# A change to a kernel

A Trainium2 kernel in raw Bass. Each change is traced through the code before it is run; then its result is given, and at the end why.

## The inputs

From the reference program:

~~~python
D_MODEL = 1024
BATCH = 1
SEQ = 256
DEPTH = 1
MIX_WIDTH = D_MODEL
S5_WIDTH = D_MODEL // 4
S5_GROUP_DIM = 16
S5_GROUPS = S5_WIDTH // S5_GROUP_DIM
S5_STATE = 64
SSD_INNER = MIX_WIDTH - S5_WIDTH
SSD_HEAD_DIM = 64
SSD_HEADS = SSD_INNER // SSD_HEAD_DIM
SSD_GROUPS = 4
SSD_HPG = SSD_HEADS // SSD_GROUPS
SSD_STATE = 128
SSD_CONV = 4
SSD_CHUNK = 128
SSD_CONV_DIM = SSD_INNER + 2 * SSD_GROUPS * SSD_STATE
IN_COLS = S5_WIDTH + SSD_INNER + SSD_CONV_DIM + SSD_HEADS
MEM_LEN = 256
XA_HEADS = 4
XA_HEAD_DIM = D_MODEL // XA_HEADS
D_FF = 256 * ((8 * D_MODEL // 3 + 255) // 256)
FFN_CONV = 3
NORM_EPS = 1e-6
DEPTH_2 = 2
N_MIXERS = 3
ROPE_THETA = 500000.0
BLOCK = 128
NEG_INF = -1e30
SWA_HEADS = 16
SWA_KV_HEADS = 4
SWA_HEAD_DIM = D_MODEL // SWA_HEADS
SWA_GROUP = SWA_HEADS // SWA_KV_HEADS
SWA_WINDOW = 128
SWA_ROT = SWA_HEAD_DIM // 4
RWKV_HEAD_DIM = 64
RWKV_HEADS = D_MODEL // RWKV_HEAD_DIM
RWKV_DECAY_LORA = 64
RWKV_A_LORA = 64
RWKV_GATE_LORA = 160
def setup_inputs(seed=0):
    out = dict(first_inputs(seed))
    for name, value in second_inputs(seed + 1).items():
        if name != "x":
            out[name + "_2"] = value
    return out
def setup_inputs(seed=0):
    import zlib
    import numpy as np
    out = dict(_drawn_inputs(seed))
    spreads = {}
    factors = {'s5_lambda_re': 200.0,
     's5_lambda_im': 3.067,
     's5_log_dt': 3.193,
     's5_b_re': 4.183,
     's5_b_im': 4.206,
     's5_c_re': 4.318,
     's5_c_im': 4.279,
     'ssd_conv_b': 3.603,
     'ssd_d': 4.634,
     'ssd_norm_w': 2.705,
     'xa_norm_w': 8.0,
     'mem_norm_w': 8.0,
     'ffn_norm_w': 3.228,
     'ffn_conv_b': 8.0,
     'swa_q_gain_2': 7.111,
     'swa_k_gain_2': 7.47,
     'swa_sinks_2': 8.0,
     'rwkv_w1_2': 4.171,
     'rwkv_w2_2': 4.148,
     'rwkv_lnx_b_2': 24.393,
     'ffn_conv_b_2': 3.328,
     'rwkv_lnx_w_2': 3.202}
    for name, (base, spread) in spreads.items():
        noise = np.random.default_rng([zlib.crc32(name.encode()), seed]).standard_normal(out[name].shape)
        drawn = base * np.exp(spread * noise) if base else spread * noise
        out[name] = __import__('jax').numpy.asarray(drawn.astype(out[name].dtype))
    for name, factor in factors.items():
        out[name] = (out[name] * factor).astype(out[name].dtype)
    return out
~~~

## The kernel

This version passes the check below. Parts that the changes do not touch are left out, as marked.

~~~python
import math
from contextlib import ExitStack
import concourse.bass as bass
import numpy as np
from concourse import mybir
D = 1024
T = 256
P = 128
TT = T // P
KB = D // P
S5_W, S5_TILES = 256, 8
INNER, HEADS, GROUPS = 768, 12, 4
HPG = HEADS // GROUPS
# ... lines 14 to 17 left out
SWA_H, SWA_KV, HD = 16, 4, 64
HALF_ROT = 8
# ... lines 20 to 24 left out
CHUNKS = [("w_in", 6), ("xa_k", 2), ("xa_v", 2), ("w_out", 2), ("xa_q", 2), ("xa_o", 2),
          ("up0", 11), ("down0", 6), ("qkv", 3), ("swa_o", 2), ("up1", 11), ("down1", 6),
          ("rw_r", 2), ("rw_k", 2), ("rw_v", 2), ("lora1", 1), ("lora2", 1), ("rw_o", 2),
          ("up2", 11), ("down2", 6)]
FIRST_CHUNK, _n = {}, 0
for _name, _count in CHUNKS:
    FIRST_CHUNK[_name] = _n
# ... lines 32 to 35 left out
STEPS = [(0, 0), (1, 0), (0, 1), (1, 1)]
HALVES = (0, 1)
SIDE = (slice(0, HD), slice(HD, P))
KEYS_AT = {(0, 4): (0, 0), (0, 5): (0, 1), (2, 0): (1, 0), (2, 1): (1, 1)}
def then_norm(name, first, norm):
    return [(name + "_a", first), (f"tx_{norm}_a", 2), (name + "_b", 4 - first), (f"tx_{norm}_b", 2)]
def tile_group(name, tt, c):
    first = 2 if name[:4] == "down" or name == "qkv" else 3
    if name == "rw_o":
        return (G["rw_o_c"], G["rw_o_b"])[c] if tt == 0 else G["rw_o_a"] + c
    at = (3 if name == "qkv" else 2) * tt + c
    return G[name + "_a"] + at if at < first else G[name + "_b"] + at - first
def norm_group(norm, tt):
    return G[f"tx_{norm}_" + "ab"[1 - tt if norm == "ffn2" else tt]]
def key_products(j, src, half_pair):
    half = half_pair // 2
    return [(f"ab{j}{src}{half}{pp}", 1, "pair") for pp in range(2)]
def levels_of(j, lv):
    out = []
    for h in HALVES:
# ... lines 56 to 61 stand in the diff
def core_pieces(j, lv):
    out = []
    if lv < 4:
        out += [key_products(j, 1, lv // 2 * 2)[lv % 2]]
    if j and (lv < 5 or STEPS[j - 1][1] == 0):
        out += tail_groups(j - 1, TAIL_AT[lv])
    if (j, lv) in KEYS_AT:
        out += [("bk%d%d" % KEYS_AT[j, lv], 1, "pair")]
    if lv >= 4 and j + 1 < len(STEPS):
        out += key_products(j + 1, 0, 2 * (lv - 4))
    if (j, lv) in GATE_AT:
        out += [("gate%d" % GATE_AT[j, lv], 1, "pair")]
    return out
def _groups():
# ... lines 76 to 90 left out
    for j in range(len(STEPS)):
        for lv in range(LEVELS):
            out += levels_of(j, lv)
            out += core_pieces(j, lv)
        out += [(f"tf{j}{h}", 1, "pair") for h in HALVES]
    for piece in ("xs", "u1", "x2", "u2", "ys"):
        out += tail_groups(3, piece)
# ... lines 98 to 115 stand in the diff
            for b in banks:
                users[b] = len(bank_of)
            bank_of.append(banks[0])
    return first, bank_of, earlier, read_at
G, BANK_OF, EARLIER, READ_AT = place_groups()
def chunk_last_group():
    last = {}
    def put(name, ends):
        for i, e in enumerate(ends):
            last[FIRST_CHUNK[name] + i] = e
# ... lines 126 to 129 left out
    for name, n in (("w_out", 2), ("xa_o", 2), ("swa_o", 2), ("rw_o", 2), ("qkv", 3)):
        put(name, [tile_group(name, 0 if name == "rw_o" else 1, c) for c in range(n)])
    for i in range(3):
        put(f"up{i}", [G[f"up{i}"] + 2 * c + 1 for c in range(11)])
        put(f"down{i}", [None] * 5 + [tile_group(f"down{i}", 1, 1)])
    put("lora1", [G["lora1"] + 1])
# ... lines 136 to 142 stand in the diff
        ("fcw0", 3 * FB), ("fcb0", FB), ("fcw1", 6 * FB), ("fcb1", 2 * FB),
        ("fcw2", 6 * FB), ("fcb2", 2 * FB),
        ("mu", 48), ("w0", 16), ("a0", 16), ("k_k", 8), ("k_a", 8), ("r_k", 8)]
# ... lines 146 to 177 left out
    for fb in range(KB):
# ... lines 179 to 220 left out
def lay_out(i):
# ... lines 222 to 225 left out
    heads = pair_order()
# ... lines 227 to 294 left out
NORMS = ["mix", "mem", "xa", "ffn0", "final", "swa", "ffn1", "rw", "ffn2"]
# ... lines 296 to 299 left out
def build(nc, io):
    ctx = ExitStack()
    with ctx:
        def sb(name, n, dt=F32):
            return ctx.enter_context(nc.sbuf_tensor(name, [P, n], dt))
        def sem(name):
            return ctx.enter_context(nc.semaphore(name))
# ... lines 307 to 323 left out
        bank = [bank_pair[i // 2][:, 512 * (i % 2):512 * (i % 2) + 512] for i in range(BANKS)]
# ... lines 325 to 340 left out
        def row(name, n, k=0):
            return rows[:, ROW[name] + k:ROW[name] + k + n]
        ident = c_("ident", P)
        psum_full = sem("psum_full")
        bank_read = [sem(f"bank{i}_read") for i in range(BANKS)]
        chunk_in = [sem(f"chunk_in{i}") for i in range(RING)]
        def bank_sem(n):
            return bank_read[BANK_OF[n]]
        def when_read(n):
            return bank_read[READ_AT[n][0]], READ_AT[n][1]
# ... lines 351 to 368 left out
        act_ready = sem("act_ready")
        qk_sums = sem("qk_sums")
        sw_max = sem("sw_max")
        masks_made = sem("masks_made")
        cum_done = sem("cum_done")
        y_centred = sem("y_centred")
        y_normalised = sem("y_normalised")
        s5_dt = sem("s5_dt")
        s5_mag = sem("s5_mag")
        s5_trig = sem("s5_trig")
        xc_tanh = sem("xc_tanh")
        xc_tap = sem("xc_tap")
# ... lines 381 to 439 left out
        def b_(n, width=512):
            return bank[BANK_OF[n]][:, 0:width]
        def pair_(n):
# ... lines 443 to 448 stand in the diff
            0, 2048, 2048, CONVB * T, 1536, 768, 768, 4 * 384, 1024, 768, 1024)
        uT, E, s5t, y5T, s5b, s5c, cw, yT = carve(15104, 512, 4096, 4608, 512, 512, 512, 512, 1536)
        y5g = thA
# ... lines 452 to 489 left out
        r_AR5 = [arena[:, 4096 + 4096 * d:8192 + 4096 * d].rearrange("p (k i a t) -> p k i a t", k=KB, i=TT, a=2)
# ... lines 491 to 493 left out
        r_vt = r_v.rearrange("p (t d) -> p t d", t=TT)
        r_yt = r_y.rearrange("p (t d) -> p t d", t=TT)
# ... lines 496 to 503 left out
        S = [[slot[14][:, 1024:1536], slot[14][:, 1536:2048]], [r_low, S_last[:, :]]]
        quads = lambda ap: ap.rearrange("p (b k c) -> p b k c", b=2, k=4)
        lent = ring.rearrange("p s (i n) -> p s i n", i=2)
        LA = [[lent[:, 0, 0], lent[:, 0, 1]], [slot[12], slot[13]]]
        LB = [[lent[:, 1, 0], lent[:, 1, 1]], [hflat, xflat]]
        heads = lambda ap: ap.rearrange("p (k a t) -> p k a t", k=8, a=2)
# ... lines 510 to 516 stand in the diff
        gn_sq = slot[2]
        r_oT = three(slot[3])
        ss = tiny(4 * len(NORMS))
        rstd = tiny(2 * len(NORMS))
        mhalf = tiny(1)
        s_lr, s_dt, s_lrdt, s_th, s_k, s_r, s_abs, s_mag, s_sin, s_cos = [tiny(8) for _ in range(10)]
        s_abr, s_abi, s_den, s_fr, s_fi, s_t1, s_t2, s_pr, s_pi, s_nsin = [tiny(8) for _ in range(10)]
        s_qr, s_qi = tiny(8), tiny(8)
        dxb, dtm, dte, dts, da, eacs, dec = [tiny(24) for _ in range(7)]
# ... lines 526 to 538 left out
        def w(name, i=0):
            return ring[:, (FIRST_CHUNK[name] + i) % RING, :]
        block = ctx.enter_context(nc.Block())
        @block.sync
        def _(sync):
            sync.wait_ge(in_x, 16)
            for n in range(N_CHUNKS):
                if n == FIRST_CHUNK["rw_o"]:
                    sync.wait_ge(psum_full, G["ab2011"] + 1)
                    sync.dma_start(gate_w, io["wall"][FIRST_CHUNK["lora2"], :, 2 * D:4 * D]).then_inc(in_gate, 16)
# ... lines 549 to 551 left out
                if n >= RING:
                    before = n - RING
                    if n in LENT:
                        sync.wait_ge(psum_full, LENT[n] + 1)
# ... lines 556 to 563 left out
        def _(act):
# ... lines 565 to 571 left out
            for loaded, dst, src in ((in_x, x, io["x_tok"].rearrange("p (t d) -> p t d", t=TT)),
# ... lines 573 to 576 left out
                act.dma_start(dst, src).then_inc(loaded, 16)
            def square(k, tt, c, src, junk):
                n = 4 * k + 2 * tt + c
                at = slice(512 * c, 512 * c + 512)
                A(junk[:, at], src[:, tt, at], ACT.Square, scale=1 / 32, accum_out=ss[:, n:n + 1]).then_inc(sumsq, 1)
# ... lines 582 to 621 left out
            A(uT, b_(G["u"]), ACT.Copy).then_inc(bank_sem(G["u"]), 1)
# ... lines 623 to 636 left out
            for i in range(4):
                n = G["xa_k"] + i
                act.wait_ge(psum_full, n + 1)
                A(kT[:, 2 * i:2 * i + 2, :], b3(n, 2, T), ACT.Copy).then_inc(bank_sem(n), 1)
            for i in range(4):
# ... lines 642 to 644 left out
                A(v_xa[:, tt, c * 512:c * 512 + 512], b_(n), ACT.Copy).then_inc(bank_sem(n), 1)
            for i in range(2):
                act.wait_ge(psum_full, G["cb"] + i + 1)
                A(cb[:, i * 512:i * 512 + 512], b_(G["cb"] + i), ACT.Copy).then_inc(bank_sem(G["cb"] + i), 1)
            for q in range(3):
# ... lines 650 to 652 left out
                A(out, b_(n).rearrange("p (f t c) -> p f t c", f=2, t=TT), ACT.Copy).then_inc(bank_sem(n), 1)
            act.wait_ge(psum_full, G["b_tok"] + 1)
            A(btok, b_(G["b_tok"]), ACT.Copy).then_inc(bank_sem(G["b_tok"]), 1)
# ... lines 656 to 658 left out
            for q in range(2):
                n = G["state"] + q
                act.wait_ge(psum_full, n + 1)
                A(prevT[:, 384 * q:384 * q + 384], b_(n, 384), ACT.Copy).then_inc(bank_sem(n), 1)
# ... lines 663 to 677 left out
            for i in range(4):
                n = G["xa_q"] + i
                act.wait_ge(psum_full, n + 1)
                A(qT[:, 2 * i:2 * i + 2, :], b3(n, 2, T), ACT.Copy).then_inc(bank_sem(n), 1)
# ... lines 682 to 689 left out
            for h in range(XA_H):
                n = G[f"xa_t{h}"]
                act.wait_ge(psum_full, n + 1)
                A(pT_xa[:, (h % 2) * 512:(h % 2) * 512 + 512], b_(n), ACT.Copy).then_inc(bank_sem(n), 1)
                n = G[f"xa_ov{h}"]
                act.wait_ge(psum_full, n + 1)
                A(oT[:, 2 * h:2 * h + 2, :], b3(n, 2, T), ACT.Copy).then_inc(bank_sem(n), 1)
# ... lines 697 to 730 left out
            for tt in range(TT):
                for c in range(3):
                    n = tile_group("qkv", tt, c)
                    act.wait_ge(psum_full, n + 1)
                    A(qkv[:, tt, c * 512:c * 512 + 512], b_(n), ACT.Copy).then_inc(bank_sem(n), 1)
# ... lines 736 to 740 left out
            for q in range(4):
                n = G["q_tr"] + q
                act.wait_ge(psum_full, n + 1)
                A(w_qT[:, 2 * q:2 * q + 2, :], b3(n, 2, T), ACT.Copy).then_inc(bank_sem(n), 1)
            act.wait_ge(psum_full, G["k_tr"] + 1)
            A(w_kT, b3(G["k_tr"], 2, T), ACT.Copy).then_inc(bank_sem(G["k_tr"]), 1)
# ... lines 747 to 755 left out
            def window_out(q):
                for i in range(4):
# ... lines 758 to 760 left out
                    A(w_pT[:, (h % 4) * 512:][:, :512], b_(n), ACT.Copy).then_inc(bank_sem(n), 1)
                n = G[f"sw_ov{q}"]
                act.wait_ge(psum_full, n + 1)
                A(w_oT[:, 2 * q:2 * q + 2, :], b3(n, 2, T), ACT.Copy).then_inc(bank_sem(n), 1)
# ... lines 765 to 776 left out
            for i in range(4):
                n = G["rw_r"] + i
                act.wait_ge(psum_full, n + 1)
                A(r_rT3[:, 2 * i:2 * i + 2, :], b3(n, 2, T), ACT.Copy).then_inc(bank_sem(n), 1)
            for i in range(4):
                n = G["rw_k"] + i
                act.wait_ge(psum_full, n + 1)
                A(r_kT3[:, 2 * i:2 * i + 2, :], b3(n, 2, T), ACT.Copy).then_inc(rw_k_copied, 1)
                act.wait_ge(*when_read(n))
                A(three(kk_sq)[:, 2 * i:2 * i + 2, :], r_kk3[:, 2 * i:2 * i + 2, :], ACT.Square).then_inc(kk_square, 1)
            for i in range(4):
# ... lines 788 to 790 left out
                A(r_vt[:, tt, c * 512:c * 512 + 512], b_(n), ACT.Copy).then_inc(bank_sem(n), 1)
# ... lines 792 to 794 left out
            A(r_low[:, T:2 * T], b_(n)[:, T:2 * T], ACT.Copy).then_inc(bank_sem(n), 1)
# ... lines 796 to 829 left out
            def evict_pair(dst, n):
                act.wait_ge(psum_full, n + 1)
                A(dst, quads_(n), ACT.Copy).then_inc(bank_sem(n), 1)
            def level(j, lv):
                for h in HALVES:
                    evict_pair(Yb[h], G[f"yl{j}{lv}{h}"])
                    if lv:
# ... lines 837 to 851 stand in the diff
                    act.wait_ge(psum_full, n + 1)
                    A(r_oT[:, 4 * q:4 * q + 4, tt * P:(tt + 1) * P], b3(n, 4, P), ACT.Copy).then_inc(bank_sem(n), 1)
            for j in range(len(STEPS)):
                for lv in range(LEVELS):
# ... lines 856 to 858 left out
                    if (j, lv) in KEYS_AT:
# ... lines 860 to 863 left out
                        A(out, pair_(n).rearrange("p a (k c) -> p a k c", k=4), ACT.Copy).then_inc(bank_sem(n), 1)
                    if (j, lv) in GATE_AT:
# ... lines 866 to 868 left out
                        A(gate_t[:, tt * D:(tt + 1) * D].rearrange("p (b n) -> p b n", b=2), pair_(n), ACT.Copy).then_inc(bank_sem(n), 1)
                for h in HALVES:
                    evict_pair(Tf[h], G[f"tf{j}{h}"])
            for tt in (1, 0):
                act.wait_ge(y_centred, 2 - tt)
                A(gn_sq[:, tt * D:(tt + 1) * D], r_yt[:, tt, :], ACT.Square).then_inc(gn_square, 1)
                if tt == 1:
                    for piece in ("xs", "u1", "x2", "u2"):
                        tail(3, piece)
# ... lines 878 to 888 left out
        def _(pe):
            mm = nc.tensor.matmul
# ... lines 891 to 922 left out
            def features_after_norm(k, norm, name, xT):
                wc = chunk(name)
                order = (1, 0) if norm == "ffn2" else (0, 1)
# ... lines 926 to 995 left out
            mm(b_(n)[:, 24:48], lhsT=c_("ones", P), rhs=da, start=True, stop=True).then_inc(psum_full, 1)
# ... lines 997 to 1037 left out
            for tt in range(TT):
                for g in range(GROUPS):
# ... lines 1040 to 1042 left out
                    mm(b_(n, 384), lhsT=c_("ones", P), rhs=triD[:, (g % 2) * 384:][:, :384], start=True, stop=True).then_inc(psum_full, 1)
# ... lines 1044 to 1067 left out
            for tt in range(TT):
                for c in range(2):
# ... lines 1070 to 1072 left out
                    for kb in range(KB):
                        src = y5T3[:, kb] if kb < 2 else yT[:, kb - 2]
# ... lines 1075 to 1254 left out
            def tile_of(j):
                d, order = STEPS[j]
                return order if d == 0 else 1 - order
# ... lines 1258 to 1268 left out
            def four_tiles(n, stationary, moving):
                q = quads_(n)
                for k in range(4):
                    for swap in (0, 1):
                        for r in (0, 1):
                            ins = mm(q[SIDE[r ^ swap], r, k], lhsT=stationary(r, swap, k), rhs=moving(r, swap, k),
                                     start=True, stop=True, tile_position=(HD * r, HD * (r ^ swap)))
                ins.then_inc(psum_full, 1)
            def unit(r, swap, k):
                return ident[SIDE[r], SIDE[r]]
            def blocks(ap):
                return lambda r, swap, k: ap[SIDE[r], r ^ swap, k]
            def level(j, lv):
                for h in HALVES:
# ... lines 1283 to 1286 left out
                    else:
                        for pp in range(2):
                            pe.wait_ge(*when_read(G[f"ab{j}0{h}{pp}"]))
                    L = heads(LA[STEPS[j][0]][h])
                    four_tiles(n, lambda r, swap, k: L[SIDE[r], 4 * swap + k, 0, SIDE[r ^ swap]], blocks(Tc[h]) if lv else unit)
# ... lines 1292 to 1295 left out
                for h in HALVES:
                    n = G[f"tl{j}{lv}{h}"]
                    free(n)
                    pe.wait_ge(*when_read(G[f"yl{j}{lv}{h}"]))
# ... lines 1300 to 1328 stand in the diff
                    for swap in (0, 1):
                        r, hl = e ^ swap, 4 * swap + 2 * (k % 2) + k // 2
                        ins = mm(pair_(n)[SIDE[e], swap, (hl % 4) * HD:(hl % 4 + 1) * HD], lhsT=Tf[h][SIDE[r], e, k],
# ... lines 1332 to 1365 stand in the diff
                free(n)
                for i in range(2):
                    pe.wait_ge(*when_read(G[f"bk{j}{i}"]))
                for f4 in range(4):
                    for s in range(2):
                        fb, hl = 4 * h + f4, 2 * f4 + s
                        out = b_(n)[SIDE[s], f4 * HD:(f4 + 1) * HD]
                        mm(out, lhsT=r_bk[:, (2 * fb + s) * HD:][:, :HD], rhs=Ub[h][:, hl * HD:(hl + 1) * HD],
                           start=True, stop=False, tile_position=(0, HD * s))
                        ins = mm(out, lhsT=r_bk[:, D + (2 * fb + s) * HD:][:, :HD],
                                 rhs=r_vt[:, tile, (2 * fb + s) * HD:][:, :HD], start=False, stop=True,
                                 tile_position=(0, HD * s))
                ins.then_inc(psum_full, 1)
            def tokens_of_keys(j, i):
                n, d, tile = G[f"bk{j}{i}"], STEPS[j][0], tile_of(j)
                free(n)
                for a in range(2):
                    for q in range(4):
                        ins = nc.tensor.transpose(pair_(n)[:, a, q * P:(q + 1) * P],
                                                  (r_bh3, r_kh3)[a][d][:, 4 * i + q, tile * P:(tile + 1) * P], ident)
                ins.then_inc(psum_full, 1)
            def gate(tt):
# ... lines 1388 to 1391 left out
                for c in range(2):
                    mm(pair_(n)[:, c, :], lhsT=r_sg[:, tt * P:(tt + 1) * P], rhs=gate_w[:, c * 512:][:, :512],
                       start=True, stop=False)
                    ins = mm(pair_(n)[:, c, :], lhsT=r_sg[0:32, T + tt * P:][:, :P], rhs=gate_w[0:32, D + c * 512:][:, :512],
                             start=False, stop=True)
                ins.then_inc(psum_full, 1)
            for h in HALVES:
                for pp in range(2):
                    products(0, 0, h, pp)
            for j in range(len(STEPS)):
                for lv in range(LEVELS):
# ... lines 1403 to 1417 stand in the diff
                        tokens_of_keys(*KEYS_AT[j, lv])
                    if lv >= 4 and j + 1 < len(STEPS):
                        for pp in range(2):
                            products(j + 1, 0, lv - 4, pp)
                    if (j, lv) in GATE_AT:
                        gate(GATE_AT[j, lv])
                for h in HALVES:
                    n = G[f"tf{j}{h}"]
# ... lines 1426 to 1441 stand in the diff
                    transposes(G[f"tx_y{tt}"] + q, [r_yt[:, tt, (4 * q + f) * P:][:, :P] for f in range(4)])
                for q in range(2):
                    pe.wait_ge(*when_read(G[f"tx_y{tt}"] + q))
                for c in range(2):
                    if tt == 0 and c == 1:
                        norm_transposes(8, 1, norm_group("ffn2", 1), xn)
                    tokens(tile_group("rw_o", tt, c), chunk("rw_o", c), 0, 512, r_oT, tt)
            ffn(2, 8, None)
        @block.vector
        def _(dve):
# ... lines 1452 to 1457 left out
            V = nc.vector
            tt_ = V.tensor_tensor
            ts_ = V.tensor_scalar
            stt = V.scalar_tensor_tensor
# ... lines 1462 to 1464 left out
            def normalise(k, tt, src, out):
                dve.wait_ge(rstd_ready, RSTD_AT[k, tt])
                ts_(out[:, tt, :], src[:, tt, :], rstd[:, 2 * k + tt:2 * k + tt + 1], None, ALU.mult).then_inc(normed, 1)
# ... lines 1468 to 1472 left out
            def residual(name, tt):
                for c in range(2):
                    n = tile_group(name, tt, c)
                    dve.wait_ge(psum_full, n + 1)
                    part = x[:, tt, c * 512:(c + 1) * 512]
                    tt_(part, part, b_(n), ALU.add).then_inc(bank_sem(n), 1)
# ... lines 1479 to 1494 left out
            V.memset(hT_flat[:, :], 0.0).then_inc(constants_made, 1)
# ... lines 1496 to 1555 left out
            def xc_silu(i):
                dve.wait_ge(xc_tanh, i + 1)
                part = xc[:, 2 * i:2 * i + 2, :]
# ... lines 1559 to 1614 left out
            V.tensor_copy(acs, b_(n, 48)).then_inc(bank_sem(n), 1)
# ... lines 1616 to 1644 left out
            for tt in range(TT):
# ... lines 1646 to 1660 left out
                def lmul(g):
                    dve.wait_ge(lc_exp, GROUPS * tt + g + 1)
                    part = Lc[:, g * 384:(g + 1) * 384].rearrange("p (h l) -> p h l", h=HPG)
                    dve.wait_ge(*when_read(G["cb"] + tt))
                    tt_(part, part, tiled(cb[:, tt * 512 + g * P:][:, :P], HPG), ALU.mult).then_inc(lc_ready, 1)
# ... lines 1666 to 1674 left out
                for q in range(2):
                    n = G[f"diag{tt}"] + q
                    dve.wait_ge(psum_full, n + 1)
                    part = y_t[:, tt, 384 * q:384 * (q + 1)]
                    tt_(part, part, b_(n, 384), ALU.add).then_inc(bank_sem(n), 1)
# ... lines 1680 to 1683 left out
            for q in range(2):
# ... lines 1685 to 1688 left out
                part = y_t[:, 1, 384 * q:384 * (q + 1)]
# ... lines 1690 to 1707 left out
            for h in range(XA_H):
# ... lines 1709 to 1711 left out
                for tt in range(TT):
                    part = p_xa[:, h * 512 + tt * T:][:, :T]
# ... lines 1714 to 1716 left out
            def ffn(i):
                nb_ = FB if i == 0 else 2 * FB
                shifts = [(1, 1), (2, 0)] if i == 0 else [(1, 0), (-1, 2)]
                def taps(n, acc, first_fb):
                    for m, (s, tap) in enumerate(shifts):
                        for j in range(2):
                            fb = first_fb + j
                            out = acc[:, j * T + s:(j + 1) * T] if s > 0 else acc[:, j * T:(j + 1) * T + s]
                            src = b_(n)[:, j * T:(j + 1) * T - s] if s > 0 else b_(n)[:, j * T - s:(j + 1) * T]
# ... lines 1726 to 1731 left out
                def finish(c):
# ... lines 1733 to 1738 left out
                    if i == 0:
# ... lines 1740 to 1743 left out
                        V.tensor_copy(mx[:, 0:1], mhalf).then_inc(act_ready, 1)
# ... lines 1745 to 1767 left out
            for tt in range(TT):
                dve.wait_ge(qk_square, tt + 1)
                V.tensor_reduce(qss[:, 20 * tt:20 * tt + 20], h64b(w_sq), AX, ALU.add).then_inc(qk_sums, 1)
                dve.wait_ge(qk_sums, tt + 1)
                part = qss[:, 20 * tt:20 * tt + 20]
# ... lines 1773 to 1775 left out
            for tt in range(TT):
# ... lines 1777 to 1780 left out
                x1, x2 = qk[:, :, 0:HALF_ROT], qk[:, :, HALF_ROT:2 * HALF_ROT]
# ... lines 1782 to 1788 left out
                tt_(x2, t[2], t[3], ALU.add).then_inc(roped, 1)
# ... lines 1790 to 1803 left out
            def window_p(q):
                for i in range(4):
# ... lines 1806 to 1810 left out
                    for tt in range(TT):
                        part = w_p[:, (h % 8) * 512 + tt * T:][:, :T]
# ... lines 1813 to 1857 left out
            for q in range(4):
                n = G["kk_bc"] + q
                dve.wait_ge(psum_full, n + 1)
                part = r_kk3[:, 2 * q:2 * q + 2, :]
                tt_(part, part, b3(n, 2, T), ALU.mult).then_inc(bank_sem(n), 1)
# ... lines 1863 to 1865 left out
            def rw_prepare(d):
# ... lines 1867 to 1869 left out
                for fb in range(KB):
                    keep, src, out = c_(f"keep{d}", T), hf3[:, fb, :], xn3[:, fb, :]
                    if d:
                        keep, src, out = keep[:, ::-1], src[:, ::-1], out[:, ::-1]
# ... lines 1874 to 1905 left out
                for h in HALVES:
                    plain, swap = slice(8 * h, 8 * h + 4), slice(8 * h + 4, 8 * h + 8)
                    step(tt_(both[:, plain, 0, :], tiled_(r_kk)[:, plain], tiled_(hflat)[:, plain], ALU.mult))
                    ins = tt_(sides(both[:, swap, 0, :]), sides(tiled_(r_kk)[:, swap])[:, :, ::-1],
                              sides(tiled_(hflat)[:, swap])[:, :, ::-1], ALU.mult)
# ... lines 1911 to 1913 left out
                if d == 0:
                    V.tensor_copy(r_bon, b_(n, 32)).then_inc(bank_sem(n), 1)
# ... lines 1916 to 1919 left out
            for r in (0, 1):
                step(V.tensor_copy(id64[SIDE[r], :], ident[SIDE[r], SIDE[r]]))
# ... lines 1922 to 1924 left out
            def products(j, src, half, pp):
                d = STEPS[j][0]
                n = G[f"ab{j}{src}{half}{pp}"]
                dve.wait_ge(psum_full, n + 1)
                dst = (LA, LB)[src][d][half][:, 1024 * pp:1024 * pp + 1024].rearrange("p (s i c) -> p s i c", s=2, i=2)
                mask = masks[:, MSK_DIR * d + 256 * pp:][:, :256].unsqueeze(1).unsqueeze(1).to_broadcast([P, 2, 2, 256])
                V.copy_predicated(dst, mask, pair_(n).rearrange("p s (i c) -> p s i c", i=2)).then_inc(bank_sem(n), 1)
            def level(j, lv):
                m0 = MSK_DIR * STEPS[j][0] + 512 + HD * lv
                mask = masks[:, m0:m0 + HD].unsqueeze(1).unsqueeze(1).to_broadcast([P, 2, 4, HD])
                for h in HALVES:
                    n = G[f"tl{j}{lv}{h}"]
                    dve.wait_ge(psum_full, n + 1)
# ... lines 1938 to 1952 stand in the diff
                dve.wait_ge(e_state, d + 1)
                S4 = S[d][h].rearrange("p (k s c) -> p k s c", k=4, s=2)
                for s in range(2):
                    ins = tt_(S4[SIDE[s], :, s, :], b3(n, 4, HD)[SIDE[s]],
                              spread(r_fac[SIDE[s], 8 * d + 4 * h:8 * d + 4 * h + 4], HD), ALU.mult)
                ins.then_inc(bank_sem(n), 1)
            def bonus_terms(tt):
                at = slice(tt * D, (tt + 1) * D)
                gate_, bonus_ = gate_t[:, at], bonus_t[:, at]
                h16 = lambda ap: ap.rearrange("p (h c) -> p h c", c=HD)
                for h in HALVES:
                    dve.wait_ge(*when_read(G[f"ss1{h}"]))
                dve.wait_ge(*when_read(G["bonus1"]))
                do(tt_(h16(bonus_), h16(r_vt[:, tt, :]), spread(r_bon[:, 16 * tt:16 * tt + 16], HD), ALU.mult))
                dve.wait_ge(in_lnx, 32)
                do(tt_(bonus_, bonus_, lnx[:, D:2 * D], ALU.add))
                dve.wait_ge(*when_read(G[f"gate{tt}"]))
                step(tt_(bonus_, bonus_, gate_, ALU.mult))
                step(tt_(gate_, gate_, lnx[:, 0:D], ALU.mult))
# ... lines 1972 to 1979 stand in the diff
                sum_, mean, var = gn_s[:, part], gn_m[:, part], gn_q[:, part]
                do(V.tensor_reduce(sum_, y16, AX, ALU.add))
                do(ts_(mean, sum_, 1 / HD, None, ALU.mult))
# ... lines 1983 to 1986 left out
                do(V.tensor_reduce(var, gn_sq[:, at].rearrange("p (h c) -> p h c", c=HD), AX, ALU.add))
# ... lines 1988 to 1991 left out
                do(tt_(r_yt[:, tt, :], r_yt[:, tt, :], gate_t[:, at], ALU.mult))
                tt_(r_yt[:, tt, :], r_yt[:, tt, :], bonus_t[:, at], ALU.add).then_inc(y_normalised, 1)
            dve.wait_ge(abkr_ready, 2)
            for d in range(2):
                for h in HALVES:
                    step(V.memset(S[d][h], 0.0))
            settle()
            dve.wait_ge(lent_zero, 2)
            for h in HALVES:
                for pp in range(2):
                    products(0, 0, h, pp)
            for j in range(len(STEPS)):
                for lv in range(LEVELS):
                    level(j, lv)
                    if lv < 4:
# ... lines 2007 to 2015 stand in the diff
                        if lv == 4 and j == 0:
                            dve.wait_ge(kept_zero, 2)
                        for pp in range(2):
# ... lines 2019 to 2026 stand in the diff
            for tt in range(TT):
                residual("down2", tt)
        @block.gpsimd
        def _(pool):
# ... lines 2031 to 2040 left out
            def inverse_root(out, src, n, count, eps, name):
                do(g.tensor_scalar(src, src, 1 / count, eps, ALU.mult, ALU.add))
                g.tensor_tensor(out, src, mhalf[0:src.shape[0]].to_broadcast([src.shape[0], n]), ALU.pow).then_inc(name, 1)
            def rms(k, tt):
                pool.wait_ge(sumsq, SUMSQ_AT[k, tt])
                n = 4 * k + 2 * tt
                do(g.tensor_scalar(ss[:, n:n + 1], ss[:, n:n + 1], EPS, ss[:, n + 1:n + 2], ALU.add, ALU.add))
                g.tensor_tensor(rstd[:, 2 * k + tt:][:, :1], ss[:, n:n + 1], mhalf, ALU.pow).then_inc(rstd_ready, 1)
# ... lines 2049 to 2084 left out
            for j in range(S5_TILES):
                pool.wait_ge(s5_scanned, j + 1)
                src = sgs[j % 2]
# ... lines 2088 to 2137 left out
~~~

## The check

Each version is built for the chip and then run in the instruction-level simulator with its race detector on. The run must end, and the outputs must be finite and agree with the reference within bounds. A version can fail by a data race, a semaphore race, a deadlock, NaN or inf, wrong values, a read of memory that it has not written, or a refusal by the build. The simulator fills memory that was never written with NaN and refuses most reads of bytes that still belong to an earlier tile.

## Change 1, to the kernel above

~~~diff
--- before.py
+++ after.py
@@ -56,6 +56,8 @@
         out += [(f"yl{j}{lv}{h}", 1, "pair")] + [(f"tt{j}{lv}{h}", 1, "pair")] * (lv > 0)
     return out + [(f"tl{j}{lv}{h}", 1, "pair") for h in HALVES]
 def tail_groups(j, piece):
+    if piece in ("xs", "x2", "ys"):
+        return [(f"{piece}{j}", 1, "pair3")]
     return [(f"{piece}{j}{h}", 1, "pair" if piece[0] == "u" else 6 + h) for h in HALVES]
 GATE_AT = {(3, 4): 1, (3, 5): 0}
 TAIL_AT = {0: "xs", 1: "u1", 2: "x2", 3: "u2", 4: "ys", 5: "ss"}
@@ -98,18 +100,21 @@
     out += [("tx_y1", 2), ("rw_o_a", 2), ("tx_y0", 2), ("rw_o_c", 1), ("tx_ffn2_a", 2), ("rw_o_b", 1), ("tx_ffn2_b", 2)]
     out += [("up2", 22), ("down2_a", 2), ("down2_b", 2)]
     return out
+FIXED_PAIRS = {f"pair{i}": [2 * i, 2 * i + 1] for i in range(4)}
 def place_groups():
     first, bank_of, earlier, read_at = {}, [], [], []
     users, reads, single, pair = {}, [0] * BANKS, 0, 0
     for name, count, *kind in _groups():
         first[name] = len(bank_of)
-        for _ in range(count):
+        for i in range(count):
             if not kind:
                 banks, single = [single], (single + 1) % BANKS
             elif kind[0] == "pair":
                 banks, pair = [2 * pair, 2 * pair + 1], (pair + 1) % 3
+            elif kind[0] in FIXED_PAIRS:
+                banks = FIXED_PAIRS[kind[0]]
             else:
-                banks = [kind[0]]
+                banks = [kind[i]]
             reads[banks[0]] += 1
             earlier.append(sorted({users[b] for b in banks if b in users}))
             read_at.append((banks[0], reads[banks[0]]))
@@ -136,7 +141,7 @@
     put("lora2", [G["al1"] + 3])
     return last
 CHUNK_LAST = chunk_last_group()
-LENT = {FIRST_CHUNK["rw_o"]: G["ys21"], FIRST_CHUNK["rw_o"] + 1: G["ys21"], FIRST_CHUNK["up2"]: G["u231"]}
+LENT = {FIRST_CHUNK["rw_o"]: G["ys2"], FIRST_CHUNK["rw_o"] + 1: G["ys2"], FIRST_CHUNK["up2"]: G["u231"]}
 COLS = [("mix_norm", 8), ("lam_re", 8), ("lam_im", 8), ("log_dt", 8), ("s5_d", 2),
         ("conv_w", 4 * CONVB), ("conv_b", CONVB), ("ssd_norm", XB), ("xa_norm", 8), ("mem_norm", 8),
         ("ffn_norm0", 8), ("ffn_norm1", 8), ("ffn_norm2", 8), ("tok_norm0", 8), ("tok_norm1", 8),
@@ -443,6 +448,8 @@
             return bank_pair[BANK_OF[n] // 2].rearrange("p (b n) -> p b n", b=2)
         def quads_(n):
             return pair_(n)[:, :, 0:256].rearrange("p b (k c) -> p b k c", k=4)
+        def both_halves(n):
+            return pair_(n).rearrange("p b (h n) -> p b h n", h=2)
         def b3(n, a, w):
             return bank[BANK_OF[n]][:, 0:a * w].rearrange("p (a w) -> p a w", a=a)
         kT, v_xa, xc, xdt, xdtd, prevT, Lc, cb, triD, thA = carve(
@@ -510,7 +517,9 @@
         half_of = lambda ap, h: ap[:, 512 * h:512 * h + 512]
         Tc, Tt, Yb = [[quads(half_of(ap, h)) for h in HALVES]
                       for ap in (lent[:, 2, 0, 0:1024], lent[:, 2, 0, 1024:2048], lent[:, 2, 1, 0:1024])]
-        Xb = [half_of(lent[:, 2, 1, 1024:2048], h) for h in HALVES]
+        Xb_both = lent[:, 2, 1, 1024:2048]
+        Xb = [half_of(Xb_both, h) for h in HALVES]
+        by_parity = lambda ap: ap.rearrange("p (h b n) -> p b h n", h=2, b=2)
         Tf = [quads(half_of(slot[11][:, 0:1024], h)) for h in HALVES]
         Ub = [half_of(slot[11][:, 1024:2048], h) for h in HALVES]
         gate_w, gate_t, lnx, bonus_t = slot[6], slot[7], slot[8], slot[10]
@@ -837,15 +846,17 @@
                         evict_pair(Tt[h], G[f"tt{j}{lv}{h}"])
             def tail(j, piece):
                 d = STEPS[j][0]
+                if piece[0] == "x":
+                    n = G[f"{piece}{j}"]
+                    act.wait_ge(psum_full, n + 1)
+                    A(by_parity(Xb_both), both_halves(n), ACT.Copy).then_inc(bank_sem(n), 1)
+                    return
                 for h in HALVES:
                     n = G[f"{piece}{j}{h}"]
                     act.wait_ge(psum_full, n + 1)
-                    if piece[0] == "x":
-                        A(Xb[h], b_(n), ACT.Copy).then_inc(bank_sem(n), 1)
-                    else:
-                        low = (piece == "u1") == (d == 0)
-                        at = slice(0, HD) if low else slice(HD, P)
-                        A(Ub[h][at].rearrange("p (b n) -> p b n", b=2), pair_(n)[at, :, 0:256], ACT.Copy).then_inc(bank_sem(n), 1)
+                    low = (piece == "u1") == (d == 0)
+                    at = slice(0, HD) if low else slice(HD, P)
+                    A(Ub[h][at].rearrange("p (b n) -> p b n", b=2), pair_(n)[at, :, 0:256], ACT.Copy).then_inc(bank_sem(n), 1)
             def y_columns(tt):
                 for q in range(2):
                     n = G[f"tx_y{tt}"] + q
@@ -1300,29 +1311,58 @@
                     if lv:
                         pe.wait_ge(*when_read(G[f"tt{j}{lv}{h}"]))
                     four_tiles(n, blocks(Tt[h]) if lv else unit, blocks(Yb[h]))
-            def x_start(j, h):
+            def adder(n):
+                pair, begun = pair_(n), set()
+                def add(h, hl, r, c, lhsT, rhs):
+                    bank_, at = hl // 4, 256 * h + HD * (hl % 4)
+                    start = (bank_, c) not in begun
+                    begun.add((bank_, c))
+                    return mm(pair[SIDE[c], bank_, at:at + HD], lhsT=lhsT, rhs=rhs, start=start, stop=True,
+                              skip_group_check=not start, tile_position=(HD * r, HD * c))
+                return add
+            def state_part(add, j, a):
+                d, tile = STEPS[j][0], tile_of(j)
+                for h in HALVES:
+                    for f in range(2):
+                        for swap in (0, 1):
+                            for c in (0, 1):
+                                for s in (0, 1):
+                                    f4 = f + 2 * (s ^ c ^ swap)
+                                    add(h, 2 * f4 + s, s, c, r_AR5[d][SIDE[s], 4 * h + f4, tile, a, SIDE[c]],
+                                        S[d][h][SIDE[s], (2 * f4 + s) * HD:(2 * f4 + s + 1) * HD])
+            def head_of(k):
+                return 4 * (k // 4) + 2 * (k % 2) + k // 2 % 2
+            def x_start(j):
                 d, order = STEPS[j]
-                n, tile, B = G[f"xs{j}{h}"], tile_of(j), heads(LB[d][h])
+                n, tile = G[f"xs{j}"], tile_of(j)
                 free(n)
-                for pp in range(2):
-                    pe.wait_ge(*when_read(G[f"ab{j}1{h}{pp}"]))
+                for h in HALVES:
+                    for pp in range(2):
+                        pe.wait_ge(*when_read(G[f"ab{j}1{h}{pp}"]))
+                    if order:
+                        pe.wait_ge(*when_read(G[f"ss{j - 2}{h}"]))
+                add = adder(n)
                 if order:
-                    pe.wait_ge(*when_read(G[f"ss{j - 2}{h}"]))
-                for f4 in range(4):
-                    fb, pp = 4 * h + f4, f4 // 2
-                    if order:
-                        mm(b_(n)[:, f4 * P:(f4 + 1) * P], lhsT=r_AR5[d][:, fb, tile, 0, :],
-                           rhs=S[d][h][:, f4 * P:(f4 + 1) * P], start=f4 == 0, stop=False)
-                    for s in range(2):
-                        k, hl = 4 * pp + 2 * s + f4 % 2, 2 * f4 + s
-                        ins = mm(b_(n)[:, hl * HD:(hl + 1) * HD], lhsT=B[:, k, 0, :],
-                                 rhs=r_vt[:, tile, (2 * fb + s) * HD:][:, :HD], start=order == 0 and hl == 0, stop=hl == 7)
+                    state_part(add, j, 0)
+                def part(h, k, r, c):
+                    hl = head_of(k)
+                    return add(h, hl, r, c, heads(LB[d][h])[SIDE[r], k, 0, SIDE[c]],
+                               r_vt[SIDE[r], tile, (8 * h + hl) * HD:][:, :HD])
+                for h in HALVES:
+                    for k in range(4):
+                        for swap in (0, 1):
+                            for r in (0, 1):
+                                part(h, k + 4 * swap, r, r ^ swap)
+                for h in HALVES:
+                    for k in range(4):
+                        for swap in (0, 1):
+                            ins = part(h, k + 4 * swap, d, (1 - d) ^ swap)
                 ins.then_inc(psum_full, 1)
             def block_solve(j, h, piece):
                 first = STEPS[j][0]
                 n, e = G[f"{piece}{j}{h}"], first if piece == "u1" else 1 - first
                 free(n)
-                pe.wait_ge(*when_read(G[f"{'xs' if piece == 'u1' else 'x2'}{j}{h}"]))
+                pe.wait_ge(*when_read(G[f"{'xs' if piece == 'u1' else 'x2'}{j}"]))
                 if piece == "u1":
                     pe.wait_ge(*when_read(G[f"tf{j}{h}"]))
                 for k in range(4):
@@ -1332,34 +1372,42 @@
                                  rhs=Xb[h][SIDE[r], hl * HD:(hl + 1) * HD], start=True, stop=True,
                                  tile_position=(HD * r, HD * e))
                 ins.then_inc(psum_full, 1)
-            def x_finish(j, h):
+            def x_finish(j):
                 first = STEPS[j][0]
-                n, L = G[f"x2{j}{h}"], heads(LA[first][h])
-                pe.wait_ge(*when_read(G[f"xs{j}{h}"]))
-                pe.wait_ge(*when_read(G[f"u1{j}{h}"]))
-                for k in range(4):
-                    for swap in (0, 1):
-                        hl, r = 4 * swap + 2 * (k % 2) + k // 2, (1 - first) ^ swap
-                        ins = mm(b_(n)[SIDE[r], hl * HD:(hl + 1) * HD], lhsT=L[SIDE[first], 4 * swap + k, 0, SIDE[r]],
-                                 rhs=Ub[h][SIDE[first], hl * HD:(hl + 1) * HD], start=False, stop=True,
-                                 skip_group_check=True, tile_position=(HD * first, HD * r))
+                n = G[f"x2{j}"]
+                pe.wait_ge(*when_read(G[f"xs{j}"]))
+                for h in HALVES:
+                    L = heads(LA[first][h])
+                    pe.wait_ge(*when_read(G[f"u1{j}{h}"]))
+                    for k in range(4):
+                        for swap in (0, 1):
+                            hl, c = head_of(k + 4 * swap), (1 - first) ^ swap
+                            at = 256 * h + HD * (hl % 4)
+                            ins = mm(pair_(n)[SIDE[c], swap, at:at + HD], lhsT=L[SIDE[first], 4 * swap + k, 0, SIDE[c]],
+                                     rhs=Ub[h][SIDE[first], hl * HD:(hl + 1) * HD], start=False, stop=True,
+                                     skip_group_check=True, tile_position=(HD * first, HD * c))
                 ins.then_inc(psum_full, 1)
-            def y_out(j, h):
+            def y_out(j):
                 d, order = STEPS[j]
-                n, tile, A, B = G[f"ys{j}{h}"], tile_of(j), heads(LA[d][h]), heads(LB[d][h])
+                n, tile = G[f"ys{j}"], tile_of(j)
                 free(n)
-                pe.wait_ge(*when_read(G[f"u2{j}{h}"]))
-                for f4 in range(4):
-                    fb = 4 * h + f4
-                    if order:
-                        mm(b_(n)[:, f4 * P:(f4 + 1) * P], lhsT=r_AR5[d][:, fb, tile, 1, :],
-                           rhs=S[d][h][:, f4 * P:(f4 + 1) * P], start=True, stop=False)
-                    for s in range(2):
-                        k, hl = 4 * (f4 // 2) + 2 * s + f4 % 2, 2 * f4 + s
-                        out = b_(n)[:, hl * HD:(hl + 1) * HD]
-                        mm(out, lhsT=A[:, k, 1, :], rhs=Ub[h][:, hl * HD:(hl + 1) * HD], start=order == 0, stop=False)
-                        ins = mm(out, lhsT=B[:, k, 1, :], rhs=r_vt[:, tile, (2 * fb + s) * HD:][:, :HD],
-                                 start=False, stop=order == 0 or s == 1)
+                for h in HALVES:
+                    pe.wait_ge(*when_read(G[f"u2{j}{h}"]))
+                add = adder(n)
+                if order:
+                    state_part(add, j, 1)
+                def part(src, h, k, r, c):
+                    hl = head_of(k)
+                    rhs = r_vt[SIDE[r], tile, (8 * h + hl) * HD:][:, :HD] if src else Ub[h][SIDE[r], hl * HD:(hl + 1) * HD]
+                    return add(h, hl, r, c, heads((LA, LB)[src][d][h])[SIDE[r], k, 1, SIDE[c]], rhs)
+                alternate = [(h, k + 4 * pp) for h in HALVES for k in range(4) for pp in range(2)]
+                for src in (1, 0):
+                    for i, (h, k) in enumerate(alternate + [(None, None)]):
+                        if k is not None:
+                            for r in (0, 1):
+                                part(src, h, k, r, r)
+                        if i:
+                            ins = part(src, *alternate[i - 1], d, 1 - d)
                 ins.then_inc(psum_full, 1)
             def s_out(j, h):
                 n, tile = G[f"ss{j}{h}"], tile_of(j)
@@ -1403,15 +1451,15 @@
                     level(j, lv)
                     if lv < 4:
                         products(j, 1, lv // 2, lv % 2)
+                    if j and lv == 0:
+                        x_start(j - 1)
+                    if j and lv == 2:
+                        x_finish(j - 1)
+                    if j and lv == 4:
+                        y_out(j - 1)
                     for h in HALVES:
-                        if j and lv == 0:
-                            x_start(j - 1, h)
                         if j and lv in (1, 3):
                             block_solve(j - 1, h, TAIL_AT[lv])
-                        if j and lv == 2:
-                            x_finish(j - 1, h)
-                        if j and lv == 4:
-                            y_out(j - 1, h)
                         if j and lv == 5 and STEPS[j - 1][1] == 0:
                             s_out(j - 1, h)
                     if (j, lv) in KEYS_AT:
@@ -1426,16 +1474,13 @@
                     free(n)
                     pe.wait_ge(*when_read(G[f"tl{j}{LEVELS - 1}{h}"]))
                     four_tiles(n, blocks(Tc[h]), unit)
-            for h in HALVES:
-                x_start(3, h)
+            x_start(3)
             for h in HALVES:
                 block_solve(3, h, "u1")
-            for h in HALVES:
-                x_finish(3, h)
+            x_finish(3)
             for h in HALVES:
                 block_solve(3, h, "u2")
-            for h in HALVES:
-                y_out(3, h)
+            y_out(3)
             for tt in (1, 0):
                 pe.wait_ge(y_normalised, 2 - tt)
                 for q in range(2):
@@ -1938,15 +1983,15 @@
                     if lv == 0:
                         dve.wait_ge(t_identity, 2 * j + h + 1)
                     V.copy_predicated(Tc[h], mask, quads_(n)).then_inc(bank_sem(n), 1)
-            def y_sum(j, h):
+            def y_sum(j):
                 d, order = STEPS[j]
-                n, tile = G[f"ys{j}{h}"], order if d == 0 else 1 - order
+                n, tile = G[f"ys{j}"], order if d == 0 else 1 - order
                 dve.wait_ge(psum_full, n + 1)
-                part = r_yt[:, tile, h * 512:(h + 1) * 512]
+                part = by_parity(r_yt[:, tile, :])
                 if j < 2:
-                    V.tensor_copy(part, b_(n)).then_inc(bank_sem(n), 1)
+                    V.tensor_copy(part, both_halves(n)).then_inc(bank_sem(n), 1)
                 else:
-                    tt_(part, part, b_(n), ALU.add).then_inc(bank_sem(n), 1)
+                    tt_(part, part, both_halves(n), ALU.add).then_inc(bank_sem(n), 1)
             def s_scale(j, h):
                 n, d = G[f"ss{j}{h}"], STEPS[j][0]
                 dve.wait_ge(psum_full, n + 1)
@@ -1972,8 +2017,7 @@
             def group_norm(tt):
                 for j in range(len(STEPS)):
                     if (STEPS[j][1] if STEPS[j][0] == 0 else 1 - STEPS[j][1]) == tt:
-                        for h in HALVES:
-                            dve.wait_ge(*when_read(G[f"ys{j}{h}"]))
+                        dve.wait_ge(*when_read(G[f"ys{j}"]))
                 y16 = r_yt[:, tt, :].rearrange("p (h c) -> p h c", c=HD)
                 part = slice(16 * tt, 16 * tt + 16)
                 at = slice(tt * D, (tt + 1) * D)
@@ -2007,9 +2051,9 @@
                         if lv == 0 and j < 2:
                             dve.wait_ge((lent_zero, kept_zero)[j], 4)
                         products(j, 1, lv // 2, lv % 2)
+                    if j and lv == 4:
+                        y_sum(j - 1)
                     for h in HALVES:
-                        if j and lv == 4:
-                            y_sum(j - 1, h)
                         if j and lv == 5 and STEPS[j - 1][1] == 0:
                             s_scale(j - 1, h)
                     if lv >= 4 and j + 1 < len(STEPS):
@@ -2019,8 +2063,7 @@
                             products(j + 1, 0, lv - 4, pp)
             group_norm(1)
             bonus_terms(0)
-            for h in HALVES:
-                y_sum(3, h)
+            y_sum(3)
             group_norm(0)
             residual_and_norm("rw_o", 8, "ffn2", "ffn_norm2")
             ffn(2)
~~~

### Trace

1. Hunks, in order.
 - `tail_groups`: xs, x2 and ys become one group per step, of kind "pair3"; u and ss keep two groups.
 - `place_groups`: `FIXED_PAIRS`, "pair3" = banks 6 and 7; `kind[0]` becomes `kind[i]`.
 - `LENT`: `ys21` becomes `ys2`.
 - New views `both_halves`, `Xb_both`, `by_parity`.
 - ACT `tail`: one copy per x piece.
 - PE: `adder`, `state_part`, `head_of`, and `x_start`, `x_finish`, `y_out` rewritten with 64x64 tiles; the waits in `block_solve` renamed.
 - PE calls leave the half loops.
 - DVE: `y_sum`, `group_norm` and their calls merged.

2. Placement. xs0 gives banks [6, 7], `BANK_OF` 6, so `pair_` takes `bank_pair[3]`. `users[6]` and `users[7]` both become xs0. `read_at` counts on bank 6 only, and `bank_sem(n)` is also bank 6, so count and increment agree. ss{j}1 still has kind 7: its `earlier` holds ys{j} through `users[7]`, and its wait goes to bank 6. xs1 and xs2 have the two ss groups of the step before in `earlier`, on banks 6 and 7; xs3 has ys2 there. The rotating "pair" stays modulo 3, so banks 0 to 5 are apart. For ss, count is 1 and `kind[0]` is the only index. Some `_groups` lines are left out; the printed groups are safe.

3. Does PE order still equal group order, on which `psum_full >= n + 1` rests? At j=1, lv=0 the groups are the ab group, then xs0; PE calls `products`, then `x_start(0)`. lv=1 gives u100-style halves h=0, 1 through `block_solve`. lv=2 gives one x2, lv=4 one ys before the next `products`, lv=5 two ss. The final sequence xs3, u130, u131, x23, u230, u231, ys3 matches. Each new function increments `psum_full` once, on its last matmul. The order agrees.

4. Column layout. `adder` puts head hl of half h in bank hl//4 at 256h + 64(hl%4). h=1, hl=6 goes to bank 1, columns 384 to 447. `both_halves` reads that as b=1, h=1, n=128. `by_parity` sends it to 512 + 256 + 128 = 896, which is 512 + 6*64, where `Xb[1]` and `r_yt` expect it. Both operands are [128, 2, 2, 256]; the DVE add has one PSUM input, and both engines may read PSUM. The layout closes.

5. Head mapping. The old loop had k = 4pp + 2s + f4%2 and hl = 2f4 + s. For k=6, f4=2, s=1, hl=5; `head_of(6)` = 4 + 0 + 1 = 5. The mapping holds for all eight k.

6. Are the dropped 64x64 blocks zero? For index 0, the last four k have swapped output sides, as `four_tiles` shows with `L[SIDE[r], 4*swap+k, 0, SIDE[r^swap]]`. `x_start` adds (r, r^swap) for both r, then (d, (1-d)^swap), exactly the crossing block that `x_finish` uses. The block from side 1-d to side d is left out, which is the non-causal one in a direction-d triangle. The lent buffers are waited on as zeroed and filled only by `copy_predicated`. Index 1 is used unswapped: the visible swap writes only `both[:, swap, 0, :]`. `y_out` adds (0,0), (1,1), (d,1-d). Mask contents are left out, but the block solve already assumes this triangle.

7. State term. For f=1, swap=0, c=0, s=1: f4 = 1 + 2 = 3, hl = 7, bank 1. Across swap, each (s, c) meets both bits, so every head meets both output sides. The old product used all 128 rows of S; S is memset to zero, and `s_scale` writes only `S4[SIDE[s], :, s, :]`, so the omitted rows are zero. The result is the same.

8. Written bits. `begun` is keyed by (bank, c). Without state, `x_start` starts (0,0) and (1,1) in bank 0, then (0,1) and (1,0) in bank 1: four starts. The Trainium skill's PSUM page says that first_mm clears the bits of the whole bank over the written quadrants. Each start precedes any other write to its region, so later first writes overwrite and second writes add. With state, `state_part` makes the four starts and the rest adds. h=1 columns have clear bits at their first write. `x_finish` adds with `start=False` onto bits left by xs, with `skip_group_check=True`. No partial sum is cleared.

9. Waits. `x_start(2)` waits ab21 for both halves and ss00, ss01; then `state_part` reads S. `y_out(2)` is behind it on PE. `x_finish` waits the single xs read, so ACT has left both banks, and u1 of each half before reading that `Ub`. ACT overwrites Xb for x2 only after `psum_full` reaches x2, behind both u1 groups. u2 waits x2. `y_out` waits u2 of both halves before any matmul, and `free(n)` covers x2. All waited events lie earlier in the ACT and DVE loops: DVE does ss{j-1} at lv=5 before the next step's tail. No cycle appears.

10. `LENT`: ys2 is the last d=0 reader of ring slots 0 and 1, and its increment rides on the last matmul; completion is in program order. Slot 2 still waits for u231, after all Xb reads. `group_norm` waits ys of the right two steps, on bank 6 counts.

11. Could two row tiles meet in one bank and quadrant? The Trainium skill's PSUM page says that this collides on hardware and is not guarded. `state_part` uses bank s^c^swap, so neighbours of one column tile go to different banks. The first loop of `x_start` has bank 0 with r=c and bank 1 with r≠c. In `y_out`, d=1, trip i=1 ends with row 1, column 0, bank 0, and trip i=2 begins with row 0, column 0, bank 0: adjacent, with no same-tile instruction between them. On silicon these may overlap. All belong to one engine's queue, and matmuls start and complete in program order, so sums land in order; whether the simulator models concurrent row tiles is not shown. The suspicion stays open as a risk rather than a certain failure.

12. Operands: lhsT and rhs share SIDE[r], the output starts at SIDE[c], and tile positions are (64r, 64c), matching the start partitions. Each output is 64 columns inside one bank: largest end 256 + 192 + 64 = 512.

13. Weighing: placement, counts, layout, bits and waits close. The riskiest new access is the row-tile alternation in `y_out`, ordered only by the PE queue; if flagged, it would be a PSUM bank conflict. With accumulation held by `start = (bank_, c) not in begun`, the forecast is a pass, with that reservation.

Verdict before the run: it passes the check (chance of passing: 62 in 100).

### Result

The version failed with a data race.

~~~text
PsumBankConflict: PSUM bank conflict (core 0): PE WRITE(banks3) and the earlier PE WRITE(banks3) both use PSUM bank 6, partitions 64-95, and nothing orders them: the earlier instruction is PE instruction #2888 and engine PE is only synchronized with PE instructions through #2822. PSUM collision: two Tensor Engine matmuls from different row tiles (stationary operands at SBUF partitions 64 and 0, tiling mode 64x64) write the same PSUM bank quadrant (partitions 64-127 and 64-127) without ordering. The PE array runs different row tiles of one tiling mode concurrently; on trn2 this is NRT error 1004 (PSUM_COLLISION) at 4 or more fp32 columns per matmul and silently wrong sums at 1-2 columns.
Prior Instruction I-4847 :  PE Matmult out=[dt.float32@banks3_set+65984:[[1024, 64], [1, 64]]] in=[dt.float32@arena_set+1966784:[[30720, 64], [1, 64]], dt.float32@weight_ring_set+793408:[[12288, 64], [1, 64]]] start_tensor_calc=False stop_tensor_calc=True tile_size=(64, 64) tile_position=(64, 64) 
Current Instruction I-4850 :  PE Matmult out=[dt.float32@banks3_set+65536:[[1024, 64], [1, 64]]] in=[dt.float32@arena_set:[[30720, 64], [1, 64]], dt.float32@weight_ring_set+4160:[[12288, 64], [1, 64]]] start_tensor_calc=False stop_tensor_calc=True tile_size=(64, 64) tile_position=(0, 64) 
~~~

## Trying a fix

Step 11 suspects this collision only in `y_out`; the message's addresses place both writes in `x_start`. I-4847 writes at 65984 = 64*1024 + 448: half 1, `k=3`, row 1, column 1, bank 6. Its lhsT is `LB[0][1]`. Two bank-7 matmuls later, I-4850, the second loop's first `part(h, k + 4 * swap, d, (1 - d) ^ swap)`, writes 65536 from row 0, also bank 6, column 1. Earlier instruction #2888 lies past #2822, so queue order alone separates them. The first loop has r = bank^c, the second r = bank^c^1; `state_part` and `y_out` mix both. Row tiles summing into one output must share its bank, so a completion wait or an explicit drain is needed. Grouping each function's products by that relation needs one wait and keeps the 64x64 tiles.

~~~diff
--- before.py
+++ after.py
@@ -373,4 +373,5 @@
         xa_max = sem("xa_max")
         act_ready = sem("act_ready")
+        rows_turned = sem("rows_turned")
         qk_sums = sem("qk_sums")
         sw_max = sem("sw_max")
@@ -1321,14 +1322,16 @@
                               skip_group_check=not start, tile_position=(HD * r, HD * c))
                 return add
-            def state_part(add, j, a):
+            def turn_rows(ins, count):
+                ins.then_inc(rows_turned, 1)
+                pe.wait_ge(rows_turned, count)
+            def state_part(add, j, a, swap):
                 d, tile = STEPS[j][0], tile_of(j)
                 for h in HALVES:
                     for f in range(2):
-                        for swap in (0, 1):
-                            for c in (0, 1):
-                                for s in (0, 1):
-                                    f4 = f + 2 * (s ^ c ^ swap)
-                                    add(h, 2 * f4 + s, s, c, r_AR5[d][SIDE[s], 4 * h + f4, tile, a, SIDE[c]],
-                                        S[d][h][SIDE[s], (2 * f4 + s) * HD:(2 * f4 + s + 1) * HD])
+                        for c in (0, 1):
+                            for s in (0, 1):
+                                f4 = f + 2 * (s ^ c ^ swap)
+                                add(h, 2 * f4 + s, s, c, r_AR5[d][SIDE[s], 4 * h + f4, tile, a, SIDE[c]],
+                                    S[d][h][SIDE[s], (2 * f4 + s) * HD:(2 * f4 + s + 1) * HD])
             def head_of(k):
                 return 4 * (k // 4) + 2 * (k % 2) + k // 2 % 2
@@ -1344,5 +1347,5 @@
                 add = adder(n)
                 if order:
-                    state_part(add, j, 0)
+                    state_part(add, j, 0, 0)
                 def part(h, k, r, c):
                     hl = head_of(k)
@@ -1353,5 +1356,8 @@
                         for swap in (0, 1):
                             for r in (0, 1):
-                                part(h, k + 4 * swap, r, r ^ swap)
+                                ins = part(h, k + 4 * swap, r, r ^ swap)
+                turn_rows(ins, 2 * j + 1)
+                if order:
+                    state_part(add, j, 0, 1)
                 for h in HALVES:
                     for k in range(4):
@@ -1395,18 +1401,19 @@
                     pe.wait_ge(*when_read(G[f"u2{j}{h}"]))
                 add = adder(n)
-                if order:
-                    state_part(add, j, 1)
                 def part(src, h, k, r, c):
                     hl = head_of(k)
                     rhs = r_vt[SIDE[r], tile, (8 * h + hl) * HD:][:, :HD] if src else Ub[h][SIDE[r], hl * HD:(hl + 1) * HD]
                     return add(h, hl, r, c, heads((LA, LB)[src][d][h])[SIDE[r], k, 1, SIDE[c]], rhs)
-                alternate = [(h, k + 4 * pp) for h in HALVES for k in range(4) for pp in range(2)]
-                for src in (1, 0):
-                    for i, (h, k) in enumerate(alternate + [(None, None)]):
-                        if k is not None:
-                            for r in (0, 1):
-                                part(src, h, k, r, r)
-                        if i:
-                            ins = part(src, *alternate[i - 1], d, 1 - d)
+                for swap in (0, 1):
+                    if order:
+                        state_part(add, j, 1, swap)
+                    for src in (1, 0):
+                        for h in HALVES:
+                            for k in range(4):
+                                for r in (0, 1):
+                                    part(src, h, k + 4 * swap, r, r)
+                                ins = part(src, h, k + 4 - 4 * swap, d, 1 - d)
+                    if swap == 0:
+                        turn_rows(ins, 2 * j + 2)
                 ins.then_inc(psum_full, 1)
             def s_out(j, h):
~~~

Each phase gives every bank and column one row tile, and the wait orders the second phase behind the first. `x_finish` and `block_solve` also keep one row per region. Calls alternate `x_start`, `y_out`, so counts run 1 to 8. In `y_out` without state, bank 1's column `d` first starts in phase two, before any other write there. Risks are one more semaphore, recognition of the self-wait, and hidden value faults; a pass is more likely than not. Chance of passing: 77 in 100.

The patched version passed the check.

The message names no function; its addresses place both writes in `x_start` of step 0. The run confirms that one completion wait in each call of `x_start` and `y_out`, with the products regrouped by row tile, satisfies the check, self-wait included; the patched version was not run on a chip. The patch cures the fault and keeps the 64x64 tiles. It holds the whole second pass behind the first and drops the old alternation in `y_out`. The splits of `state_part` and `y_out` were not tested apart from the one in `x_start`.

## Why change 1 failed

The deciding rule is in the message and on the Trainium skill's PSUM page: different row tiles of one tiling mode may not write one bank quadrant at the same time, and software has to order them. Disjoint columns do not help.

Before the change, `x_start` and `y_out` used full-height matmuls, such as `lhsT=B[:, k, 0, :]`, and so had no separate row tiles. The old `x_finish` did use a 64-row tile, but only behind the wait for the read of xs. `four_tiles` keeps row r in bank r.

A run on a chip would be at risk: for such writes at 64 columns the page gives error 1004. This kernel was not run on one.

The trace in hindsight. Step 11 went wrong. It stated the rule, found a true adjacent conflict in `y_out`, then set it aside with "matmuls start and complete in program order, so sums land in order". That rule asks software for the order between row tiles, so queue order is no answer.

It also checked `x_start` only inside the first loop and did not look at the join with the second, which the message reports.

Its line on `state_part` was false too. Bank `s ^ c ^ swap` differs between the two values of `s` under one `swap` and `c`, but c=0, s=1, swap=0 and the next matmul of that column tile, c=0, s=0, swap=1, both write the second bank from different rows, three matmuls apart. Step 13 kept only the `y_out` conflict, as a reservation, and its claim that the waits close was false, since no completion wait parted the row tiles.

To carry over. When matmuls use different row tiles of one tiling mode, list the row tile of each write per PSUM bank and quadrant, across loop joins as well. At every change of row tile there, the later write must come behind the completion of the earlier one, through a wait or an explicit drain, new or already standing, since PE queue order does not supply it.
